# A change to a kernel

A Trainium2 kernel in raw Bass. Each change is traced through the code before it is run; then its result is given, and at the end why.

## The inputs

From the reference program:

~~~python
D_MODEL = 2048
BATCH = 1
SEQ = 256
DEPTH = 1
HEAD_DIM = 64
N_MIX_HEADS = D_MODEL // HEAD_DIM
A_HEADS = 3 * N_MIX_HEADS // 8
B_GROUPS = N_MIX_HEADS // 4
C_HEADS = N_MIX_HEADS - A_HEADS - B_GROUPS
A_WIDTH = A_HEADS * HEAD_DIM
B_WIDTH = B_GROUPS * HEAD_DIM
C_WIDTH = C_HEADS * HEAD_DIM
D_MIX = A_WIDTH + B_WIDTH + C_WIDTH
DILATED_PATTERNS = ((128, 1), (512, 4), (2048, 16))
BLOCK = 128
REL_BUCKETS = 32
REL_MAX_DISTANCE = 2048
CHUNK = 128
W_LORA = 64
A_LORA = 64
G_LORA = 256
C_LORA = W_LORA + A_LORA + G_LORA
C_IN_COLS = 3 * C_WIDTH + C_LORA
RWKV_GN_EPS = 64e-5
MEM_TOKENS = 256
MEM_HEADS = 4
MEM_HEAD_DIM = 128
MEM_INNER = MEM_HEADS * MEM_HEAD_DIM
D_FF = 5632
CONV_WIDTH = 3
IN_COLS = 3 * A_WIDTH + 2 * B_WIDTH + C_IN_COLS
NORM_EPS = 1e-6
NEG_INF = -1e30
DEPTH_2 = 2
GRID_W = 64
CTX_LEN = 256
D_MIX_2 = D_MODEL
D_CONV = D_MIX_2 // 4
D_ATTN = D_MIX_2 // 2
D_POOL = D_MIX_2 // 4
N_HEADS = 8
V_DIM = D_ATTN // N_HEADS
QK_DIM = V_DIM // 2
def setup_inputs(seed=0):
    out = dict(first_inputs(seed))
    for name, value in second_inputs(seed + 1).items():
        if name != "x":
            out[name + "_2"] = value
    return out
def setup_inputs(seed=0):
    import zlib
    import numpy as np
    out = dict(_drawn_inputs(seed))
    spreads = {}
    factors = {'rwkv_a0': 2.91,
     'rwkv_k_k': 38.327,
     'rwkv_ln_bias': 8.0,
     'ffn_conv_b': 6.769,
     'ctx_2': 4.477,
     'c_ctx_2': 2.921,
     'lam_q1_2': 8.0,
     'lam_k1_2': 8.0,
     'lam_q2_2': 64.0,
     'lam_k2_2': 64.0,
     'subln_g_2': 57.28,
     'pool_scale_2': 46.123}
    for name, (base, spread) in spreads.items():
        noise = np.random.default_rng([zlib.crc32(name.encode()), seed]).standard_normal(out[name].shape)
        drawn = base * np.exp(spread * noise) if base else spread * noise
        out[name] = jnp.asarray(drawn.astype(out[name].dtype))
    for name, factor in factors.items():
        out[name] = (out[name] * factor).astype(out[name].dtype)
    return out
~~~

## The kernel

This version passes the check below. Parts that the changes do not touch are left out, as marked.

~~~python
import math
from contextlib import ExitStack
import numpy as np
import concourse.bass as bass
from concourse import mybir
F32 = mybir.dt.float32
ACT = mybir.ActivationFunctionType
ALU = mybir.AluOpType
AX = mybir.AxisListType
P = 128
T = 256
D = 2048
KC = D // P
# ... lines 14 to 17 left out
FT = FF // P
HALF = FT // 2
MEM_HEADS = 4
HEADS2 = 8
SLOTS = 4
SLOT = HALF * P
RMS1_EPS, GN_EPS, RMS2_EPS, LN2_EPS = 1e-6, 64e-5, 1e-5, 1e-5
# ... lines 25 to 30 left out
TILE0, SLAB0 = {}, {}
_t = _s = 0
for _name, _nt, _ns in STAGES:
    TILE0[_name], SLAB0[_name] = _t, _s
# ... lines 35 to 89 left out
def build(nc, d):
    with ExitStack() as ctx:
# ... lines 92 to 94 left out
        arena = ctx.enter_context(nc.sbuf_tensor("arena", [P, SIZE], F32))
        bk = [ctx.enter_context(nc.psum_tensor(f"bank{i}", [P, 512], F32)) for i in range(8)]
        class Area:
            def __init__(self, start, size):
                self.start, self.at, self.end = start, start, start + size
            def take(self, n):
                self.at += n
                assert self.at <= self.end, (self.at, self.end)
                return arena[:, self.at - n:self.at]
        def tiles(ap, n=T):
            return ap.rearrange("p (t n) -> p t n", n=n)
        whole = Area(0, SIZE)
        ring = whole.take(SLOTS * SLOT)
        x_all, h_all, y_all = whole.take(2 * KC * T), whole.take(2 * KC * T), whole.take(2 * KC * T)
        Z_AT = whole.at
        z_all = whole.take(48 * T)
        slot = [ring[:, i * SLOT:(i + 1) * SLOT] for i in range(SLOTS)]
        X, H, Y = ([tiles(a[:, s * KC * T:(s + 1) * KC * T]) for s in range(2)] for a in (x_all, h_all, y_all))
        H2 = h_all.rearrange("p (s t n) -> p t s n", s=2, n=T)
# ... lines 114 to 119 left out
        def vec(name):
            o, n = VOFF[name]
            return vecs[:, o:o + n]
        MOD = whole.take(96 * 2).rearrange("p (t s) -> p t s", s=2)
        lam = whole.take(16)
# ... lines 125 to 127 left out
        w_in_slot = [sem(f"w_in_slot{i}") for i in range(SLOTS)]
        gemm_done, gemm_free = sem("gemm_done"), sem("gemm_free")
# ... lines 130 to 132 left out
        h_ready, y_ready, x_ready = sem("h_ready"), sem("y_ready"), sem("x_ready")
        named = {}
        def S(name):
            if name not in named:
                named[name] = sem(name)
            return named[name]
        class Chain:
# ... lines 140 to 145 left out
            def loop(self, i, per):
                self.base, self.i, self.per, self.n = self.base + self.n, i, per, 0
            def end(self, times):
                assert self.n == self.per, f"{self.n} steps in the loop's body, {self.per} said"
                self.base, self.i, self.n = self.base + self.per * times, None, 0
# ... lines 151 to 161 left out
        def at(view, i):
            if isinstance(i, int):
                return view[:, i, :]
            return view[:, bass.ds(i, 1), :].rearrange("p a n -> p (a n)")
# ... lines 166 to 210 left out
        cv = [f1.take(T) for _ in range(4)]
        gl = [f1.take(T) for _ in range(2)]
        c_rows = h_all[:, KC * T:].rearrange("p (s k) -> p s k", s=2)
        mod_w = [y_all[:, KC * T + n * D:KC * T + (n + 1) * D] for n in range(2)]
        mod_junk = x_all[:, KC * T:KC * T + D]
        macc = f1.take(8)
# ... lines 217 to 227 stand in the diff
        d_p = [hh.take(512) for _ in range(4)]
# ... lines 229 to 238 stand in the diff
            for dst, src in ((kbase, d["k_base"]), (vecs, d["vecs"]), (x_all[:, 0:KC * T], d["xT"])):
                sp.dma_start(dst, src).then_inc(loaded, 16)
            WEIGHTS = {"in1": "w_in", "out1": "w_out", "kv": "w_kv", "q": "w_q", "wo": "w_o",
                       "up": "w_up", "down": "w_down", "in20": "w_in2", "out20": "w_out2", "in21": "w_in2",
# ... lines 243 to 247 left out
            for name, nt, ns in STAGES:
                src, s0, t0 = d[WEIGHTS[name]], SLAB0[name], TILE0[name]
                off = ns if name in ("in21", "out21") else 0
                size = src.shape[2]
                def load(k, at):
                    sp.dma_start(slot[(s0 + k) % SLOTS][:, 0:size],
                                 src[at, :, :].rearrange("a p n -> p (a n)") if not isinstance(at, int) else src[at, :, :]
                                 ).then_inc(w_in_slot[(s0 + k) % SLOTS], 16)
                def one(k):
                    if s0 + k >= SLOTS:
                        sp.wait_ge(gemm_done, used[s0 + k - SLOTS])
# ... lines 259 to 262 left out
                if full >= 2:
                    with sp.Fori(0, full) as i:
                        for j in range(SLOTS):
                            sp.wait_ge(gemm_done, i * (SLOTS * nt // ns if nt != 47 else SLOTS) + used[s0 + j])
# ... lines 267 to 272 left out
            sp.dma_start(d["out"], x_all[:, 0:KC * T]).then_inc(S("stored"), 16)
            sp.wait_ge(S("stored"), 16)
        @block.gpsimd
        def _(pool):
            def load(dst, src, name):
                pool.dma_start(dst, src).then_inc(S(name), 16)
# ... lines 279 to 294 left out
            pool.wait_ge(gemm_done, TILE0["kv"] + TILES["kv"])
# ... lines 296 to 299 left out
            with pool.Fori(0, 47) as i:
                for n in range(2):
                    pool.wait_ge(S("mod_used"), i * 2 + (n + 1))
                    pool.dma_start(mod_w[n], d["w_mod"][bass.ds(i * 2 + (n + 2), 1), :, :].rearrange("a p n -> p (a n)")
                                   ).then_inc(S(f"mod_slot{n}"), 16)
            pool.wait_ge(S("mod_used"), 96)
# ... lines 306 to 315 stand in the diff
            sums, all_sums = [0], [0]
            def colsum(buf, n, width, after=None):
                if all_sums[0]:
                    pe.wait_ge(S("sum_read"), all_sums[0])
                all_sums[0] += 1
                if after:
                    pe.wait_ge(gemm_free, TILE0[after] + TILES[after])
# ... lines 323 to 328 left out
            def gemm(name, rhs, width, chunks=KC, first=0, n=None):
                n = TILES[name] if n is None else n
                t0, s0 = TILE0[name] + first, SLAB0[name] + first
                def tile(j, i):
                    s = s0 + j
                    pe.wait_ge(w_in_slot[s % SLOTS], (i + (s // SLOTS + 1)) * 16)
                    if not (isinstance(i, int) and t0 + 4 * i + j < 2):
                        pe.wait_ge(gemm_free, i * 4 + (t0 + j - 1))
                    w = slot[s % SLOTS]
                    for k in range(chunks):
                        last = mm(bk[(t0 + j) % 2][:, 0:width], w[:, k * P:(k + 1) * P], rhs(k),
                                  start=(k == 0), stop=(k == chunks - 1))
                    last.then_inc(gemm_done, 1)
                if t0 < 2:
                    for j in range(4):
                        tile(j, 0)
                    t0, s0, n = t0 + 4, s0 + 4, n - 4
                turns(pe, n, tile)
# ... lines 347 to 351 left out
            mm(bk[3][:, 0:4], ones, lam[:, 0:4], start=True, stop=True).then_inc(S("lam_mm"), 1)
            colsum(H[0], KC, T)
            pe.wait_ge(h_ready, 1)
# ... lines 355 to 390 left out
            for g in range(8):
                ct, o = g // 2, 64 * (g % 2)
# ... lines 393 to 397 left out
            with pe.Fori(0, C_TILES) as i:
# ... lines 399 to 490 left out
                mm(bk[5][:, 0:T], head_ones, bonus, start=True, stop=True).then_inc(S("rw_yi"), 1)
                pe.wait_ge(S("gn"), i * 2 + 1)
                mm(bk[2][:, 0:T], head_ones, yy, start=True, stop=True).then_inc(S("gn_sum"), 1)
                pe.wait_ge(S("gn"), i * 2 + 2)
                mm(bk[3][:, 0:T], head_ones, tmp, start=True, stop=True).then_inc(S("gn_sum"), 1)
# ... lines 496 to 498 left out
            pe.wait_ge(y_ready, 1)
            gemm("out1", lambda k: Y[0][:, k, :], T)
            pe.wait_ge(h_ready, 2)
# ... lines 502 to 504 left out
            pe.wait_ge(h_ready, 3)
# ... lines 506 to 525 left out
            for n in range(16):
                s = SLAB0["wo"] + n // 4
                pe.wait_ge(w_in_slot[s % SLOTS], 16 * (s // SLOTS + 1))
                pe.wait_ge(gemm_free, TILE0["wo"] + n - 1)
# ... lines 530 to 532 left out
                last.then_inc(gemm_done, 1)
            colsum(H[0], KC, T, "wo")
            colsum(H[0], KC, T)
            pe.wait_ge(h_ready, 4)
            gemm("up", lambda k: H[0][:, k, :], T)
            pe.wait_ge(S("f_act"), FT + 1)
            def down(j, i):
                s = SLAB0["down"] + 2 * j
                pe.wait_ge(gemm_free, i * 2 + (TILE0["down"] + j - 1))
                for half in range(2):
                    pe.wait_ge(w_in_slot[(s + half) % SLOTS], (i + ((s + half) // SLOTS + 1)) * 16)
                    for k in range(HALF):
                        last = mm(bk[(TILE0["down"] + j) % 2][:, 0:T], slot[(s + half) % SLOTS][:, k * P:(k + 1) * P],
                                  Z[:, half * HALF + k, :], start=(half == 0 and k == 0), stop=(half == 1 and k == HALF - 1))
# ... lines 547 to 602 stand in the diff
                w = 512 if layer == 0 else T
                src = X2 if layer == 0 else X[0]
                colsum(src, KC, w)
                colsum(H2 if layer == 0 else H[0], KC, w)
        @block.scalar
        def _(act):
# ... lines 609 to 614 left out
            def root(w=T):
                std()
                f(stat[:, 0:w], stat[:, 0:w], ACT.Sqrt).then_inc(std_ready, 1)
            def evac(name, dst, func=ACT.Copy, width=T, first=0, n=None, squares=None, view=None):
                n = TILES[name] if n is None else n
                t0 = TILE0[name] + first
                def tile(j, i):
                    act.wait_ge(gemm_done, i * 4 + (t0 + j + 1))
                    b = bk[(t0 + j) % 2][:, 0:width]
                    if view:
                        b = b.rearrange("p (s n) -> p s n", n=view)
                    last = f(dst(i * 4 + j), b, func)
                    if squares is not None:
                        last = f(at(squares, i * 4 + j), b, ACT.Square)
                    last.then_inc(gemm_free, 1)
                turns(act, n, tile)
            act.wait_ge(loaded, 48)
            f(h_all[:, 0:KC * T], x_all[:, 0:KC * T], ACT.Square).then_inc(sq_ready, 1)
            act.wait_ge(S("lam_mm"), 1)
            f(lam[:, 4:8], bk[3][:, 0:4], ACT.Exp).then_inc(S("lam_exp"), 1)
            root()
            evac("in1", lambda t: at(Z, t))
            act.wait_ge(gemm_free, TILE0["in1"] + 47)
            act.sem_inc(S("a_out"), 1)
            with act.Fori(0, A_TILES) as i:
                act.copy(at_v, at(Z, i + 2 * A_TILES)).then_inc(S("a_v"), 1)
                act.wait_ge(S("a_vt"), i + 1)
                act.copy(at_vt, bk[4][:, 0:T].rearrange("p (t n) -> p t n", n=P)).then_inc(S("a_vtok"), 1)
# ... lines 643 to 648 left out
                for hd in range(2):
                    act.wait_ge(S("a_pt"), i * 2 + (hd + 1))
                    act.copy(at_pt[hd], bk[5 + hd][:, 0:384]).then_inc(S("a_ptok"), 1)
                act.wait_ge(S("a_o"), i + 1)
                act.copy(at(Y[0], i), bk[7][:, 0:T]).then_inc(S("a_out"), 1)
# ... lines 654 to 702 left out
            f(h_all[:, 0:KC * T], x_all[:, 0:KC * T], ACT.Square).then_inc(sq_ready, 1)
            root()
            evac("q", lambda t: at(Z, t + 24))
            act.wait_ge(gemm_free, TILE0["q"] + 4)
            act.sem_inc(S("c_out"), 1)
            with act.Fori(0, MEM_HEADS) as i:
                act.wait_ge(S("c_out"), i + 1)
                act.copy(c_q, at(Z, i + 24))
                act.copy(c_v, at(Z, i + 20)).then_inc(S("c_stage"), 1)
                act.wait_ge(S("c_vt"), i + 1)
                act.copy(c_vt, bk[3][:, 0:T].rearrange("p (t n) -> p t n", n=P)).then_inc(S("c_vtok"), 1)
                act.wait_ge(S("c_max"), i + 1)
                for t in range(2):
                    last = f(c_p[:, t, :], bk[2][:, t * T:(t + 1) * T], ACT.Exp, scale=P ** -0.5,
                             bias=c_nm[:, t:t + 1], accum_out=c_den[:, t:t + 1])
                last.then_inc(S("c_exp"), 1)
                act.wait_ge(S("c_pt"), i + 1)
                act.copy(c_pt.rearrange("p t n -> p (t n)"), bk[4][:, :]).then_inc(S("c_ptok"), 1)
                act.wait_ge(S("c_o"), i + 1)
                act.copy(at(Y[0], i), bk[5][:, 0:T]).then_inc(S("c_out"), 1)
            for n in range(16):
                act.wait_ge(gemm_done, TILE0["wo"] + n + 1)
                b = bk[(TILE0["wo"] + n) % 2][:, 0:T]
                act.copy(Z[:, n, :], b)
                f(H[0][:, n, :], b, ACT.Square).then_inc(gemm_free, 1)
            root()
            act.wait_ge(x_ready, 2)
            f(h_all[:, 0:KC * T], x_all[:, 0:KC * T], ACT.Square).then_inc(sq_ready, 1)
            root()
            act.wait_ge(S("c_loaded"), 32)
            f(h_all[:, KC * T:], h_all[:, KC * T:], ACT.Silu).then_inc(S("c_silu"), 1)
            convf = vec("convf").rearrange("p (t w) -> p t w", w=4)
            def up(j, i):
                if j == 0:
                    act.wait_ge(S("f_act"), i * 2 + 1)
                act.wait_ge(gemm_done, i * 4 + (TILE0["up"] + j + 1))
# ... lines 739 to 741 left out
                if j % 2:
                    act.wait_ge(gemm_free, i * 4 + (TILE0["up"] + j))
# ... lines 744 to 747 left out
            for layer in range(2):
                name, w = f"in2{layer}", 512 // (layer + 1)
                ns = 2 - layer
                def z_to(o, width):
                    return lambda t: at(Z5[:, :, 0:width], t + o)
                def y_to(o):
                    if ns == 2:
                        return lambda t: (Y2[:, t + o] if isinstance(t, int) else
# ... lines 756 to 801 stand in the diff
                for s in range(ns):
                    last = f(h_all[:, s * KC * T:(s + 1) * KC * T], x_all[:, s * KC * T:(s + 1) * KC * T], ACT.Square)
                last.then_inc(sq_ready, 1)
                root(w)
        @block.vector
        def _(dve):
# ... lines 808 to 810 left out
            def stt(out, in0, scalar, in1, op0=ALU.mult, op1=ALU.mult):
                return v.scalar_tensor_tensor(out, in0, scalar, in1, op0, op1)
            def tt(out, in0, in1, op=ALU.mult):
                return v.tensor_tensor(out, in0, in1, op)
            def ts(out, in0, s1, s2=None, op0=ALU.mult, op1=ALU.add):
                if s2 is None:
                    return v.tensor_scalar(out, in0, s1, None, op0)
                return v.tensor_scalar(out, in0, s1, s2, op0, op1)
            def wait_sum():
                counts["sum"] += 1
                dve.wait_ge(sum_ready, counts["sum"])
            def rstd(n, eps, w=T):
                wait_sum()
                ts(stat[:, 0:w], bk[7][:, 0:w], 1.0 / n, eps).then_inc(var_ready, 1)
                counts["std"] += 1
                dve.wait_ge(std_ready, counts["std"])
# ... lines 827 to 833 stand in the diff
                return last
            def add_norm(src, gain):
                rstd(D, RMS1_EPS)
                step(normed(src, src, gain, KC))
                step(tt(X[0].rearrange("p t n -> p (t n)"), X[0].rearrange("p t n -> p (t n)"),
                        src.rearrange("p t n -> p (t n)"), ALU.add))
                dve.sem_inc(x_ready, 1)
# ... lines 841 to 843 left out
            tt(lam[:, 0:4], vec("lamq"), vec("lamk")).then_inc(S("lam_prod"), 1)
# ... lines 845 to 855 left out
            normed(H[0], X[0], gains(0), KC).then_inc(h_ready, 1)
# ... lines 857 to 863 left out
            dve.sem_inc(S("sgu_masked"), 1)
            dve.wait_ge(S("G_loaded"), 16)
            dve.wait_ge(gemm_free, TILE0["in1"] + 47)
            with dve.Fori(0, A_TILES) as i:
# ... lines 868 to 880 left out
                for hd in range(2):
# ... lines 882 to 885 left out
                    ts(at_s[hd][:, T:T + P], at_s[hd][:, T:T + P], den[:, 0:1]).then_inc(S("a_p"), 1)
# ... lines 887 to 1034 left out
            with dve.Fori(0, MEM_HEADS) as i:
# ... lines 1036 to 1038 left out
                ts(c_nm, c_nm, P ** -0.5).then_inc(S("c_max"), 1)
# ... lines 1040 to 1047 left out
            normed(H[0], X[0], gains(4), KC).then_inc(h_ready, 1)
            convf = vec("convf").rearrange("p (t w) -> p t w", w=4)
            def modulation(j, i):
                dve.wait_ge(S(f"mod_slot{j % 2}"), i * 32 + (16 * (j // 2) + 16))
                for c in range(2):
                    done = S("mod_used" if c else "mod_half")
                    v.scalar_tensor_tensor(mod_junk, mod_w[j % 2], 1.0, c_rows[:, c, :], ALU.mult, ALU.mult,
                                           accum_out=macc[:, 2 * j + c:2 * j + c + 1]).then_inc(done, 1)
# ... lines 1056 to 1060 left out
            def up(j, i):
                dve.wait_ge(S("f_part"), i * 4 + (j + 1))
                par, b = at(convf, i * 4 + j), bk[(TILE0["up"] + j) % 2]
                stt(cv[j][:, 1:T], b[:, 0:T - 1], par[:, 1:2], cv[j][:, 1:T], op1=ALU.add).then_inc(S("f_tap"), 1)
                dve.wait_ge(S("f_tap"), i * 4 + (j + 1))
                stt(cv[j][:, 2:T], b[:, 0:T - 2], par[:, 0:1], cv[j][:, 2:T], op1=ALU.add).then_inc(gemm_free, 1)
                if j % 2:
                    dve.wait_ge(gemm_free, i * 4 + (TILE0["up"] + j + 1))
# ... lines 1069 to 1071 left out
            dve.sem_inc(S("f_act"), 1)
# ... lines 1073 to 1080 left out
            dve.wait_ge(S("ctx_loaded"), 16)
# ... lines 1082 to 1086 left out
            step(modulate(0, 1))
            add_norm(Y[0], gains(5))
            step(modulate(0, 0))
            dve.sem_inc(h_ready, 1)
# ... lines 1091 to 1166 stand in the diff
                for g in range(4):
                    u = pool_u[:, g, 0:ns, :]
                    step(v.tensor_copy(pd[0][:, 0:ns, 8:8 + T], u))
                    a, b = pd
                    for m in range(g + 1):
                        lo, hi = (1, 0) if m == 0 else (2 ** (m - 1), 2 ** (m - 1))
                        e = (1, 2, 4, 8)[m]
# ... lines 1174 to 1180 stand in the diff
                        dve.wait_ge(S("p_mm"), n + 1)
                        step(stt(Y[s][:, 12 + g, :], bk[2][:, 0:T], vec("pscale")[:, 4 * layer + g:4 * layer + g + 1],
                                 Y[s][:, 12 + g, :]))
                    if g < 3:
# ... lines 1185 to 1190 stand in the diff
                        z = Z5[:, t, s * T:(s + 1) * T]
                        gate = MOD[:, layer * 48 + 32 + t:layer * 48 + 33 + t, s]
                        step(ts(z, z, gate))
                        last = stt(X[s][:, t, :], X[s][:, t, :], ALPHA, z, op1=ALU.add)
                    step(last)
                dve.sem_inc(sq_ready, 1)
                wait_sum()
                mean = bk[7][:, 0:w].rearrange("p (s n) -> p s n", n=T)
# ... lines 1199 to 1201 left out
                dve.sem_inc(S("sum_read"), 1)
                dve.sem_inc(S("centred"), 1)
# ... lines 1204 to 1210 left out
                if layer == 0:
                    for s in range(2):
                        step(modulate(1, s))
                    dve.sem_inc(h_ready, 1)
            dve.sem_inc(S("result"), 1)
def tiled(w, chunks):
    k, n = w.shape
# ... lines 1218 to 1223 stand in the diff
    a = {k: np.asarray(v) for k, v in a.items()}
    f = np.float32
    zeros = np.zeros
    lam = lambda x, y: np.concatenate([np.concatenate([a[x], a[y]]).T, zeros((64, 4), f)])
    rw = np.stack([cols(p.reshape(-1)) for p in (
# ... lines 1229 to 1231 left out
    order = np.arange(88).reshape(2, 44).T.reshape(-1)
# ... lines 1233 to 1242 left out
    up = tiled(a["ffn_w_up"][0], KC)[order]
    down = tiled(a["ffn_w_down"][0], FT)
# ... lines 1245 to 1248 left out
    arrays = {
        "vecs": np.concatenate([vecs[n] for n, _ in VECS], 1),
        "xT": act(a["x"][0]), "memT": act(a["mem"][0]), "ctxT": act(a["ctx_2"][0]),
        "w_mod": a["w_mod_2"].transpose(0, 2, 1).reshape(96, P, D),
        "c_rows": np.stack([a["c_2"][0], a["c_ctx_2"]]),
# ... lines 1254 to 1260 stand in the diff
        "pool_w": a["pool_w_2"].transpose(0, 2, 1, 3).reshape(2, P, 4 * P),
        **shape_constants(),
    }
    nc = bacc.Bacc("TRN2", target_bir_lowering=False, num_devices=1)
    d = {}
    for name in arrays:
        arrays[name] = np.ascontiguousarray(arrays[name])
        d[name] = nc.dram_tensor(f"in_{name}", arrays[name].shape, F32, kind="ExternalInput").ap()
# ... lines 1269 to 1274 stand in the diff
    y = r.results[0]["out_x"]
    return y.reshape(P, KC, T).transpose(2, 1, 0).reshape(1, T, D)
~~~

## The check

Each version is built for the chip and then run in the instruction-level simulator with its race detector on. The run must end, and the outputs must be finite and agree with the reference within bounds. A version can fail by a data race, a semaphore race, a deadlock, NaN or inf, wrong values, a read of memory that it has not written, or a refusal by the build. The simulator fills memory that was never written with NaN and refuses most reads of bytes that still belong to an earlier tile.

## Change 1, to the kernel above

~~~diff
--- before.py
+++ after.py
@@ -217,11 +217,12 @@
         b2 = Area(SCR.start, SCR.end - SCR.start)
         pool_u = b2.take(4 * 512).rearrange("p (t s n) -> p t s n", s=2, n=T)
         krope = b2.take(2 * T + P)
+        conv_tap = b2.take(3)
         rope_cos, rope_sin, rope_perm = krope[:, 0:T], krope[:, T:2 * T], krope[:, 2 * T:2 * T + P]
         Z5 = tiles(z_all, 512)
-        hh = Area(SLOTS * SLOT + 2 * KC * T, 2 * KC * T)
-        kpool = tiles(hh.take(4 * T))
-        poolw = tiles(hh.take(4 * P), P)
+        hh = Area(SLOTS * SLOT, 2 * KC * T)
+        kpool = [slot[g][:, KC * P:KC * P + T] for g in range(4)]
+        poolw = [slot[g][:, KC * P + T:KC * P + T + P] for g in range(4)]
         d_q = [hh.take(T) for _ in range(2)]
         d_k, d_v, d_vt = hh.take(512), hh.take(512), tiles(hh.take(512), P)
         D_P_AT = hh.at
@@ -229,10 +230,12 @@
         d_at = tiles(hh.take(1024))
         d_sq, d_t1, d_t2 = hh.take(T), hh.take(T), hh.take(T)
         d_nm, d_den = hh.take(4), hh.take(4)
+        conv_in = tiles(hh.take(4 * 512), 512)
         PADN = T + 16
         pp = Area(D_P_AT, 2048)
         pd = [pp.take(2 * PADN).rearrange("p (s n) -> p s n", s=2) for _ in range(2)]
         pool_d = pp.take(512)
+        CALLS = [[(0, 0, 4, 4, 24), (1, 1, 2, 4, 40)], [(2, 0, 4, 8, 24)]]
         block = ctx.enter_context(nc.Block())
         @block.sync
         def _(sp):
@@ -306,10 +309,20 @@
             load(x_all[:, KC * T:], d["ctxT"], "ctx_loaded")
             pool.wait_ge(S("f_act"), FT + 1)
             load(krope, d["k_rope"], "rope_loaded")
+            pool.wait_ge(gemm_done, TILE0["down"] + 16)
+            for g in range(4):
+                load(kpool[g], d["k_pool"][:, g * T:(g + 1) * T], "pool_loaded")
+                load(poolw[g], d["pool_w"][0, :, g * P:(g + 1) * P], "pool_loaded")
             for layer in range(2):
-                pool.wait_ge(gemm_done, TILE0[f"in2{layer}"] + 56)
-                load(kpool, d["k_pool"].rearrange("p (g n) -> p g n", n=T), "pool_loaded")
-                load(poolw, d["pool_w"][layer].rearrange("p (g n) -> p g n", n=P), "pool_loaded")
+                w = (2 - layer) * KC * T
+                pool.wait_ge(h_ready, 4 + layer)
+                pool.dma_start(d["x_save"][:, 0:w], x_all[:, 0:w]).then_inc(S("x_saved"), 16)
+                pool.wait_ge(S("x_saved"), 16 * (layer + 1))
+                pool.wait_ge(y_ready, 2 + layer)
+                load(x_all[:, 0:w], d["x_save"][:, 0:w], "x_back")
+                if layer == 0:
+                    for g in range(4):
+                        load(poolw[g], d["pool_w"][1, :, g * P:(g + 1) * P], "pool_loaded")
         @block.tensor
         def _(pe):
             mm = nc.tensor.matmul
@@ -547,56 +560,80 @@
                 last.then_inc(gemm_done, 1)
             turns(pe, 16, down, unit=2)
             colsum(H[0], KC, T, "down")
-            def diff_attention(call, s):
-                keys = 4 if s == 0 else 2
-                with pe.Fori(0, HEADS2) as i:
+            def two_heads(i, name, layer, call, s, keys, beside, first):
+                width = 512 // (layer + 1)
+                rhs = (lambda k: H2[:, k]) if layer == 0 else (lambda k: H[0][:, k, :])
+                def projection():
+                    for j in range(beside):
+                        t, sl = TILE0[name] + first + j, SLAB0[name] + first + j
+                        pe.wait_ge(w_in_slot[sl % SLOTS], (i * (beside // SLOTS) + (sl // SLOTS + 1)) * 16)
+                        pe.wait_ge(gemm_free, i * beside + (t - 1))
+                        for k in range(KC):
+                            last = mm(bk[t % 2][:, 0:width], slot[sl % SLOTS][:, k * P:(k + 1) * P], rhs(k),
+                                      start=(k == 0), stop=(k == KC - 1))
+                            if k == KC - 1:
+                                last.then_inc(gemm_done, 1)
+                            if k % 4 == 3:
+                                yield
+                quarters = projection()
+                def beside_it(n):
+                    for _ in range(n * beside // 4):
+                        next(quarters)
+                for hd in range(2):
+                    n = i * 2 + (call * HEADS2 + hd + 1)
+                    pe.wait_ge(S("d_stage"), n)
                     if s == 0:
-                        pe.wait_ge(S("d_stage"), i + (call * HEADS2 + 1))
-                        mm(bk[2][:, 0:T], rope_perm, Z5[:, bass.ds(i, 1), 0:T].rearrange("p a n -> p (a n)"), start=True, stop=True)
-                        mm(bk[2][:, T:2 * T], rope_perm, Z5[:, bass.ds(i + 8, 1), 0:T].rearrange("p a n -> p (a n)"),
-                           start=True, stop=True).then_inc(S("d_rot"), 1)
-                    pe.wait_ge(S("d_stage"), i + (call * HEADS2 + 1))
+                        for half, z in ((0, 0), (T, 8)):
+                            last = mm(bk[2][:, half:half + T], rope_perm,
+                                      Z5[:, bass.ds(i * 2 + (hd + z), 1), 0:T].rearrange("p a n -> p (a n)"),
+                                      start=True, stop=True)
+                        last.then_inc(S("d_rot"), 1)
                     for t in range(keys):
                         last = nc.tensor.transpose(bk[3][:, t * P:(t + 1) * P], d_v[:, t * P:(t + 1) * P], ident)
                     last.then_inc(S("d_vt"), 1)
-                    pe.wait_ge(S("d_q"), i + (call * HEADS2 + 1))
+                    beside_it(2)
+                    pe.wait_ge(S("d_q"), n)
                     for comp in range(2):
                         for qt in range(2):
                             last = mm(bk[4 + 2 * comp + qt][:, 0:keys * P], d_q[comp][:, qt * P:(qt + 1) * P],
                                       d_k[:, 0:keys * P], start=True, stop=True)
                     last.then_inc(S("d_s"), 1)
-                    pe.wait_ge(S("d_a"), i + (call * HEADS2 + 1))
-                    pe.wait_ge(S("d_vtok"), i + (call * HEADS2 + 1))
+                    beside_it(3)
+                    pe.wait_ge(S("d_a"), n)
+                    pe.wait_ge(S("d_vtok"), n)
                     for kt in range(keys):
                         for qt in range(2):
                             last = nc.tensor.transpose(bk[2 + kt // 2][:, (kt % 2) * T + qt * P:(kt % 2) * T + (qt + 1) * P],
                                                        d_p[qt][:, kt * P:(kt + 1) * P], ident)
                     last.then_inc(S("d_at"), 1)
-                    pe.wait_ge(S("d_attok"), i + (call * HEADS2 + 1))
+                    beside_it(1)
+                    pe.wait_ge(S("d_attok"), n)
                     for kt in range(keys):
                         last = mm(bk[6][:, 0:T], d_vt[:, kt, :], d_at[:, kt, :], start=(kt == 0), stop=(kt == keys - 1))
                     last.then_inc(S("d_o"), 1)
-                    pe.wait_ge(S("d_osq"), i + (call * HEADS2 + 1))
+                    beside_it(1)
+                    pe.wait_ge(S("d_osq"), n)
                     mm(bk[7][:, 0:T], ones, d_sq, start=True, stop=True).then_inc(S("d_ss"), 1)
+                    beside_it(1)
+                assert next(quarters, None) is None
             for layer in range(2):
                 name = f"in2{layer}"
-                pe.wait_ge(h_ready, 5 + layer)
+                pe.wait_ge(h_ready, 4 + layer)
                 if layer == 0:
-                    gemm(name, lambda k: H2[:, k], 512)
+                    gemm(name, lambda k: H2[:, k], 512, n=24)
                 else:
-                    gemm(name, lambda k: H[0][:, k, :], T, n=24)
-                    gemm(name, lambda k: H2[:, k], 512, first=24, n=16)
-                    gemm(name, lambda k: H[0][:, k, :], T, first=40, n=16)
+                    gemm(name, lambda k: H[0][:, k, :], T, n=8)
+                    gemm(name, lambda k: H2[:, k], 512, first=8, n=16)
                 pe.wait_ge(S("rope_loaded"), 16)
-                diff_attention(2 * layer, 0)
-                if layer == 0:
-                    diff_attention(1, 1)
-                pe.wait_ge(S("pool_loaded"), 32 * (layer + 1))
+                for call in CALLS[layer]:
+                    with pe.Fori(0, HEADS2 // 2) as i:
+                        two_heads(i, name, layer, *call)
+                pe.wait_ge(S("pool_loaded"), 128 + 64 * layer)
                 for g in range(4):
                     for s in range(2 - layer):
                         n = g * (2 - layer) + s + 8 * layer
                         pe.wait_ge(S("p_diff"), n + 1)
-                        mm(bk[2][:, 0:T], poolw[:, g, :], pool_d[:, s * T:(s + 1) * T], start=True, stop=True
+                        mm(bk[2][:, 0:T], poolw[g], pool_d[:, s * T:(s + 1) * T], start=True, stop=True
                            ).then_inc(S("p_mm"), 1)
                 pe.wait_ge(y_ready, 2 + layer)
                 gemm(f"out2{layer}", (lambda k: Y2[:, k]) if layer == 0 else (lambda k: Y[0][:, k, :]), 512 if layer == 0 else T)
@@ -756,46 +793,61 @@
                                           Y2[:, bass.ds(t + o, 1)].rearrange("p a s n -> p (a s) n"))
                     return lambda t: at(Y[0], t + o)
                 vw = T if ns == 2 else None
-                evac(name, z_to(0, w), width=w, n=12)
-                evac(name, z_to(12, w), ACT.Silu, width=w, first=12, n=4)
-                act.wait_ge(S("conv_done"), layer + 1)
-                evac(name, z_to(0, w), width=w, first=16, n=8)
-                evac(name, z_to(8, 512), width=512, first=24, n=16)
-                evac(name, y_to(4), ACT.Silu, width=w, first=40, n=8, view=vw)
-                if layer == 0:
-                    evac(name, lambda t: pool_u[:, t], width=w, first=48, n=4, view=T)
-                else:
-                    evac(name, lambda t: pool_u[:, t, 0, :], width=w, first=48, n=4)
-                evac(name, y_to(12), ACT.Silu, width=w, first=52, n=4, view=vw)
-                act.wait_ge(gemm_free, TILE0[name] + 56)
-                act.wait_ge(gemm_done, TILE0[name] + 56)
-                for call, s in (((0, 0), (1, 1)) if layer == 0 else ((2, 0),)):
-                    keys = 4 if s == 0 else 2
-                    with act.Fori(0, HEADS2) as i:
-                        o = call * HEADS2
-                        act.wait_ge(S("d_y"), i + (o + 1))
-                        if s == 0:
-                            act.copy(d_v, at(Z5, i + 16))
-                            act.copy(d_k[:, T:512], at(Z5[:, :, T:512], i + 8)).then_inc(S("d_stage"), 1)
-                        else:
-                            act.copy(d_v[:, 0:T], at(Z5[:, :, T:512], i + 16))
-                            act.copy(d_k[:, 0:T], at(Z5[:, :, T:512], i + 8)).then_inc(S("d_stage"), 1)
-                        act.wait_ge(S("d_vt"), i + (o + 1))
-                        act.copy(d_vt[:, 0:keys], bk[3][:, 0:keys * P].rearrange("p (t n) -> p t n", n=P)
-                                 ).then_inc(S("d_vtok"), 1)
-                        act.wait_ge(S("d_max"), i + (o + 1))
-                        for n in range(4):
-                            last = f(d_p[n][:, 0:keys * P], bk[4 + n][:, 0:keys * P], ACT.Exp, scale=0.125,
-                                     bias=d_nm[:, n:n + 1], accum_out=d_den[:, n:n + 1])
-                        last.then_inc(S("d_exp"), 1)
-                        act.wait_ge(S("d_at"), i + (o + 1))
-                        for b in range(keys // 2):
-                            last = act.copy(d_at[:, 2 * b:2 * b + 2].rearrange("p t n -> p (t n)"), bk[2 + b][:, :])
-                        last.then_inc(S("d_attok"), 1)
-                        act.wait_ge(S("d_o"), i + (o + 1))
-                        f(d_sq, bk[6][:, 0:T], ACT.Square).then_inc(S("d_osq"), 1)
-                        act.wait_ge(S("d_var"), i + (o + 1))
-                        f(d_t1, d_t1, ACT.Sqrt).then_inc(S("d_std"), 1)
+                evac(name, z_to(0, w), width=w, n=8)
+                evac(name, z_to(8, 512), width=512, first=8, n=16)
+                act.wait_ge(gemm_free, TILE0[name] + 24)
+                act.wait_ge(S("x_saved"), 16 * (layer + 1))
+                def beside(i, j, per, first):
+                    t = TILE0[name] + first + j
+                    act.wait_ge(gemm_done, i * per + (t + 1))
+                    b = bk[t % 2][:, 0:w]
+                    if per == 4 and first == 40:
+                        j += 4
+                    if j < 2:
+                        f(y_to(4)(i * 2 + j), b.rearrange("p (s n) -> p s n", n=T) if vw else b, ACT.Silu).then_inc(gemm_free, 1)
+                    elif j == 2:
+                        dst = pool_u.rearrange("p t s n -> p t (s n)")[:, :, 0:w]
+                        act.copy(at(dst, i), b).then_inc(gemm_free, 1)
+                    elif j == 3:
+                        f(y_to(12)(i), b.rearrange("p (s n) -> p s n", n=T) if vw else b, ACT.Silu).then_inc(gemm_free, 1)
+                    else:
+                        if j == 4:
+                            act.wait_ge(S("conv_done"), i + (4 * layer + 1))
+                        f(conv_in[:, j - 4, 0:w], b, ACT.Silu if j == 7 else ACT.Copy).then_inc(gemm_free, 1)
+                for call, s, keys, per, first in CALLS[layer]:
+                    with act.Fori(0, HEADS2 // 2) as i:
+                        for hd in range(2):
+                            n = i * 2 + (call * HEADS2 + hd + 1)
+                            t0 = hd * per // 2
+                            act.wait_ge(S("d_y"), n)
+                            if s == 0:
+                                act.copy(d_v, at(Z5, i * 2 + (16 + hd)))
+                                act.copy(d_k[:, T:512], at(Z5[:, :, T:512], i * 2 + (8 + hd))).then_inc(S("d_stage"), 1)
+                            else:
+                                act.copy(d_v[:, 0:T], at(Z5[:, :, T:512], i * 2 + (16 + hd)))
+                                act.copy(d_k[:, 0:T], at(Z5[:, :, T:512], i * 2 + (8 + hd))).then_inc(S("d_stage"), 1)
+                            act.wait_ge(S("d_vt"), n)
+                            act.copy(d_vt[:, 0:keys], bk[3][:, 0:keys * P].rearrange("p (t n) -> p t n", n=P)
+                                     ).then_inc(S("d_vtok"), 1)
+                            if per == 8:
+                                beside(i, t0, per, first)
+                            act.wait_ge(S("d_max"), n)
+                            for m in range(4):
+                                last = f(d_p[m][:, 0:keys * P], bk[4 + m][:, 0:keys * P], ACT.Exp, scale=0.125,
+                                         bias=d_nm[:, m:m + 1], accum_out=d_den[:, m:m + 1])
+                            last.then_inc(S("d_exp"), 1)
+                            beside(i, t0 + (1 if per == 8 else 0), per, first)
+                            act.wait_ge(S("d_at"), n)
+                            for b in range(keys // 2):
+                                last = act.copy(d_at[:, 2 * b:2 * b + 2].rearrange("p t n -> p (t n)"), bk[2 + b][:, :])
+                            last.then_inc(S("d_attok"), 1)
+                            if per == 8:
+                                beside(i, t0 + 2, per, first)
+                            act.wait_ge(S("d_o"), n)
+                            f(d_sq, bk[6][:, 0:T], ACT.Square).then_inc(S("d_osq"), 1)
+                            act.wait_ge(S("d_var"), n)
+                            f(d_t1, d_t1, ACT.Sqrt).then_inc(S("d_std"), 1)
+                            beside(i, t0 + per // 2 - 1, per, first)
                 name = f"out2{layer}"
                 evac(name, z_to(0, w), width=w)
                 act.wait_ge(S("centred"), layer + 1)
@@ -827,7 +879,8 @@
                 dve.sem_inc(S("sum_read"), 1)
                 step(v.reciprocal(stat[:, 0:w], stat[:, 0:w]))
             def spread(ap, times):
-                return ap.rearrange("p (a n) -> p a n", a=1).to_broadcast([P, times, ap.shape[1]])
+                one = ap.rearrange("p (a n) -> p a n", a=1)
+                return one.to_broadcast([P, times, ap.shape[1]]) if times > 1 else one
             def normed(dst, src, gain, n):
                 for k in range(n):
                     last = stt(dst[:, k, :], src[:, k, :], gain[:, k:k + 1], stat[:, 0:T])
@@ -1091,76 +1144,83 @@
             for layer in range(2):
                 ns, w = 2 - layer, 512 // (layer + 1)
                 name = f"in2{layer}"
-                dve.wait_ge(gemm_free, TILE0[name] + 16)
-                u, bb, c, g = (Z5[:, 4 * n:4 * n + 4, 0:w] for n in range(4))
-                conv2 = vec("conv2")[:, 12 * layer:12 * layer + 12]
-                step(tt(c, c, u))
-                for ct in range(4):
-                    last = ts(u[:, ct], c[:, ct], conv2[:, 4 + ct:5 + ct])
-                step(last)
-                for ct in range(4):
-                    us, vs = (a[:, ct].rearrange("p (s n) -> p s n", n=T) for a in (u, c))
-                    step(stt(us[:, :, 1:T], vs[:, :, 0:T - 1], conv2[:, ct:ct + 1], us[:, :, 1:T], op1=ALU.add))
-                    step(stt(us[:, :, 0:T - 1], vs[:, :, 1:T], conv2[:, 8 + ct:9 + ct], us[:, :, 0:T - 1], op1=ALU.add))
-                step(tt(bb, bb, g))
-                for s in range(ns):
-                    last = tt(Y[s][:, 0:4], u[:, :, s * T:(s + 1) * T], bb[:, :, s * T:(s + 1) * T])
-                last.then_inc(S("conv_done"), 1)
-                dve.wait_ge(gemm_free, TILE0[name] + 56)
-                dve.wait_ge(gemm_done, TILE0[name] + 56)
+                conv2 = vec("conv2")[:, 12 * layer:12 * layer + 12].rearrange("p (k c) -> p c k", c=4)
+                def convolve(i):
+                    u, c, b, g = (conv_in[:, m, 0:w] for m in range(4))
+                    tap = conv_tap
+                    step(v.tensor_copy(tap, at(conv2, i)))
+                    step(tt(c, c, u))
+                    step(ts(u, c, tap[:, 1:2]))
+                    us, cs_ = (a.rearrange("p (s n) -> p s n", n=T) for a in (u, c))
+                    step(stt(us[:, :, 1:T], cs_[:, :, 0:T - 1], tap[:, 0:1], us[:, :, 1:T], op1=ALU.add))
+                    step(stt(us[:, :, 0:T - 1], cs_[:, :, 1:T], tap[:, 2:3], us[:, :, 0:T - 1], op1=ALU.add))
+                    step(tt(b, b, g))
+                    for s in range(ns):
+                        last = tt(at(Y[s], i), u[:, s * T:(s + 1) * T], b[:, s * T:(s + 1) * T])
+                    last.then_inc(S("conv_done"), 1)
+                dve.wait_ge(gemm_free, TILE0[name] + 24)
+                dve.wait_ge(S("x_saved"), 16 * (layer + 1))
                 for hd in range(2):
                     last = v.memset(d_q[hd], 0.0)
                 step(last)
                 dve.wait_ge(S("rope_loaded"), 16)
                 if layer == 0:
                     dve.sem_inc(S("d_y"), 1)
-                for call, s in (((0, 0), (1, 1)) if layer == 0 else ((2, 0),)):
-                    keys = 4 if s == 0 else 2
-                    o = call * HEADS2
-                    with dve.Fori(0, HEADS2) as i:
-                        step.loop(i, 12 if s == 0 else 7)
-                        if s == 0:
-                            ro = 0 if call == 0 else HEADS2
-                            q, k = at(Z5[:, :, 0:T], i), at(Z5[:, :, 0:T], i + 8)
-                            dve.wait_ge(S("d_rot"), i + (ro + 1))
-                            tt(d_t1, q, rope_cos)
-                            step(tt(d_t2, bk[2][:, 0:T], rope_sin))
-                            step(tt(d_t1, d_t1, d_t2, ALU.add))
-                            v.tensor_copy(d_q[0][0:64, :], d_t1[0:64, :])
-                            step(v.tensor_copy(d_q[1][64:P, :], d_t1[64:P, :]))
-                            tt(d_t1, k, rope_cos)
-                            step(tt(d_t2, bk[2][:, T:2 * T], rope_sin))
-                            step(tt(d_k[:, 0:T], d_t1, d_t2, ALU.add))
-                            dve.sem_inc(S("d_q"), 1)
-                        else:
-                            q = at(Z5[:, :, T:2 * T], i)
-                            v.tensor_copy(d_q[0][0:64, :], q[0:64, :])
-                            v.tensor_copy(d_q[1][64:P, :], q[64:P, :]).then_inc(S("d_q"), 1)
-                        dve.wait_ge(S("d_s"), i + (o + 1))
-                        for n in range(4):
-                            last = v.reduce_max(d_nm[:, n:n + 1], bk[4 + n][:, 0:keys * P], AX.X, negate=True)
-                        step(last)
-                        ts(d_nm, d_nm, 0.125).then_inc(S("d_max"), 1)
-                        dve.wait_ge(S("d_exp"), i + (o + 1))
-                        step(v.reciprocal(d_den, d_den))
-                        step(ts(d_den[:, 2:4], d_den[:, 2:4], lam[:, 10 + layer:11 + layer]))
-                        for qt in range(2):
-                            last = ts(d_p[qt][:, 0:keys * P], d_p[qt][:, 0:keys * P], d_den[:, qt:qt + 1])
-                        step(last)
-                        for qt in range(2):
-                            last = stt(d_p[qt][:, 0:keys * P], d_p[2 + qt][:, 0:keys * P], d_den[:, 2 + qt:3 + qt],
-                                       d_p[qt][:, 0:keys * P], op1=ALU.add)
-                        last.then_inc(S("d_a"), 1)
-                        dve.wait_ge(S("d_ss"), i + (o + 1))
-                        ts(d_t1, bk[7][:, 0:T], 1.0 / P, RMS2_EPS).then_inc(S("d_var"), 1)
-                        dve.wait_ge(S("d_std"), i + (o + 1))
-                        step(v.reciprocal(d_t1, d_t1))
-                        step(tt(d_t1, bk[6][:, 0:T], d_t1))
-                        y = at(Y[s], i + 4)
-                        step(stt(y, d_t1, vec("subln")[:, layer:layer + 1], y))
-                        dve.sem_inc(S("d_y"), 1)
-                    step.end(HEADS2)
-                dve.wait_ge(S("pool_loaded"), 32 * (layer + 1))
+                    dve.sem_inc(S("conv_done"), 1)
+                for call, s, keys, per, first in CALLS[layer]:
+                    with dve.Fori(0, HEADS2 // 2) as i:
+                        step.loop(i, 24 + (6 if per == 8 else 0) if s == 0 else 14 + 6)
+                        for hd in range(2):
+                            n = i * 2 + (call * HEADS2 + hd + 1)
+                            if s == 0:
+                                rot = i * 2 + ((0 if call == 0 else HEADS2) + hd + 1)
+                                q, k = at(Z5[:, :, 0:T], i * 2 + hd), at(Z5[:, :, 0:T], i * 2 + (8 + hd))
+                                dve.wait_ge(S("d_rot"), rot)
+                                tt(d_t1, q, rope_cos)
+                                step(tt(d_t2, bk[2][:, 0:T], rope_sin))
+                                step(tt(d_t1, d_t1, d_t2, ALU.add))
+                                v.tensor_copy(d_q[0][0:64, :], d_t1[0:64, :])
+                                step(v.tensor_copy(d_q[1][64:P, :], d_t1[64:P, :]))
+                                tt(d_t1, k, rope_cos)
+                                step(tt(d_t2, bk[2][:, T:2 * T], rope_sin))
+                                step(tt(d_k[:, 0:T], d_t1, d_t2, ALU.add))
+                                dve.sem_inc(S("d_q"), 1)
+                            else:
+                                q = at(Z5[:, :, T:2 * T], i * 2 + hd)
+                                v.tensor_copy(d_q[0][0:64, :], q[0:64, :])
+                                v.tensor_copy(d_q[1][64:P, :], q[64:P, :]).then_inc(S("d_q"), 1)
+                            dve.wait_ge(S("d_s"), n)
+                            for m in range(4):
+                                last = v.reduce_max(d_nm[:, m:m + 1], bk[4 + m][:, 0:keys * P], AX.X, negate=True)
+                            step(last)
+                            ts(d_nm, d_nm, 0.125).then_inc(S("d_max"), 1)
+                            dve.wait_ge(S("d_exp"), n)
+                            step(v.reciprocal(d_den, d_den))
+                            step(ts(d_den[:, 2:4], d_den[:, 2:4], lam[:, 10 + layer:11 + layer]))
+                            for qt in range(2):
+                                last = ts(d_p[qt][:, 0:keys * P], d_p[qt][:, 0:keys * P], d_den[:, qt:qt + 1])
+                            step(last)
+                            for qt in range(2):
+                                last = stt(d_p[qt][:, 0:keys * P], d_p[2 + qt][:, 0:keys * P], d_den[:, 2 + qt:3 + qt],
+                                           d_p[qt][:, 0:keys * P], op1=ALU.add)
+                            last.then_inc(S("d_a"), 1)
+                            dve.wait_ge(S("d_ss"), n)
+                            ts(d_t1, bk[7][:, 0:T], 1.0 / P, RMS2_EPS).then_inc(S("d_var"), 1)
+                            dve.wait_ge(S("d_std"), n)
+                            step(v.reciprocal(d_t1, d_t1))
+                            step(tt(d_t1, bk[6][:, 0:T], d_t1))
+                            if s == 0:
+                                dve.wait_ge(gemm_free, i * per + (TILE0[name] + first + hd + 1))
+                            y = at(Y[s], i * 2 + (4 + hd))
+                            step(stt(y, d_t1, vec("subln")[:, layer:layer + 1], y))
+                            dve.sem_inc(S("d_y"), 1)
+                        if per == 8 or s == 1:
+                            dve.wait_ge(gemm_free, i * per + (TILE0[name] + first + per))
+                            convolve(i)
+                    step.end(HEADS2 // 2)
+                dve.wait_ge(S("conv_done"), 4 * (layer + 1) + 1)
+                dve.wait_ge(gemm_free, TILE0[name] + 56)
+                dve.wait_ge(S("pool_loaded"), 128 + 64 * layer)
                 for a in pd:
                     last = v.memset(a[:, 0:ns], 0.0)
                 step(last)
@@ -1174,7 +1234,7 @@
                         step(tt(b[:, 0:ns, e:PADN - e], a[:, 0:ns, e - lo:PADN - e - lo], a[:, 0:ns, e + hi:PADN - e + hi], ALU.add))
                         a, b = b, a
                     mean = a[:, 0:ns, 8:8 + T]
-                    step(tt(mean, mean, kpool[:, g:g + 1, :].to_broadcast([P, ns, T])))
+                    step(tt(mean, mean, spread(kpool[g], ns)))
                     for s in range(ns):
                         n = g * ns + s + 8 * layer
                         tt(pool_d[:, s * T:(s + 1) * T], mean[:, s], u[:, s], ALU.subtract).then_inc(S("p_diff"), 1)
@@ -1185,6 +1245,7 @@
                         v.memset(pd[0][:, 0:ns, 0:8], 0.0)
                         step(v.memset(pd[0][:, 0:ns, 8 + T:], 0.0))
                 dve.sem_inc(y_ready, 1)
+                dve.wait_ge(S("x_back"), 16 * (layer + 1))
                 for t in range(KC):
                     dve.wait_ge(gemm_free, TILE0[f"out2{layer}"] + t + 1)
                     for s in range(ns):
@@ -1218,6 +1279,11 @@
     return np.ascontiguousarray(w.reshape(chunks, P, n // P, P).transpose(2, 1, 0, 3).reshape(n // P, P, chunks * P))
 def cols(v):
     return v.reshape(-1, P).T
+def in2_order():
+    qkv = list(range(16, 40))
+    gates = [[40 + 2 * p, 41 + 2 * p, 48 + p, 52 + p] for p in range(4)]
+    conv = [[p, 8 + p, 4 + p, 12 + p] for p in range(4)]
+    return [qkv + sum(gates, []) + sum(conv, []), qkv + sum((g + c for g, c in zip(gates, conv)), [])]
 def kernel(**a):
     import concourse.bacc as bacc
     from concourse.bass_utils import run_bass_kernel_spmd as run
@@ -1254,7 +1320,7 @@
         "w_in": tiled(a["w_in"][0], KC), "w_out": tiled(a["w_out"][0], KC), "w_kv": tiled(a["mem_wkv"][0], KC),
         "w_q": tiled(a["mem_wq"][0], KC), "w_o": o.reshape(4, 4, P, 512).transpose(0, 2, 1, 3).reshape(4, P, 2048),
         "w_up": up, "w_down": down.reshape(16, P, 2, SLOT).transpose(0, 2, 1, 3).reshape(32, P, SLOT),
-        "w_in2": np.concatenate([tiled(w, KC) for w in a["w_in_2"]]),
+        "w_in2": np.concatenate([tiled(w, KC)[o] for w, o in zip(a["w_in_2"], in2_order())]),
         "w_out2": np.concatenate([tiled(w, KC) for w in a["w_out_2"]]),
         "ups": np.concatenate([wa, gup], 2).reshape(P, C_TILES * 3 * P),
         "sgu_w": a["sgu_w"][0].transpose(2, 0, 1).reshape(P, 8 * P), "sgu_b": a["sgu_b"][0],
@@ -1269,6 +1335,7 @@
     d["sgu_w"] = d["sgu_w"].rearrange("p (g n) -> p g n", n=P)
     d["ups"] = d["ups"].rearrange("p (g n) -> p g n", n=3 * P)
     d["skew"] = nc.dram_tensor("skew", (A_HEADS * P * 384,), F32, kind="Internal").ap()
+    d["x_save"] = nc.dram_tensor("x_save", (P, 2 * KC * T), F32, kind="Internal").ap()
     d["out"] = nc.dram_tensor("out_x", (P, KC * T), F32, kind="ExternalOutput").ap()
     build(nc, d)
     r = run(nc, [{f"in_{n}": v for n, v in arrays.items()}], core_ids=[0])
~~~

### Trace

1. Inventory, in the diff's order.
- Areas: `conv_tap` is added to `b2`; `hh` moves from `h_all` to `x_all`; `kpool` and `poolw` move to the slot tails; `conv_in` and `CALLS` are new.
- gpsimd: eight `pool_loaded` loads after down; then per layer a wait on `h_ready`, a save to `x_save`, and a reload on `x_back`.
- PE: `two_heads` interleaves projection tiles with attention; the wait before in2 becomes `pe.wait_ge(h_ready, 4 + layer)`.
- ACT: `beside` evacuates the projection tiles inside the attention loop.
- DVE: `convolve` runs per channel tile; attention takes two heads per trip; `spread` takes `times` of 1; a wait on `x_back` is added.
- Host: `in2_order` permutes the weight tiles; `x_save` is a DRAM tensor.

2. Space of `hh` (8192 floats). `d_q` 512, `d_k`/`d_v`/`d_vt` 1536, `d_p` 2048, `d_at` 1024, `d_sq`/`d_t1`/`d_t2` 768, `d_nm`/`d_den` 8, `conv_in` 2048: total 7944, which fits. `pp` holds 1088 + 512 = 1600 of 2048.

3. Slot tails. SLOT = 22·128 = 2816. `kpool[g]` covers 2048..2304 and `poolw[g]` covers 2304..2432. in2 and out2 rows are 2048 wide, so their loads write only 0:2048. The down stage fills whole slots, but `pool.wait_ge(gemm_done, TILE0["down"] + 16)` puts the pool loads after its last matmul. Closed.

4. `pool_loaded`. Eight loads give 128, four more give 192 = 128 + 64. The second set follows `y_ready` 2, which DVE raises only after its 128 wait and the last `p_mm`; so the old `poolw` has been read by then. Closed.

5. Tile counts. Layer 0: 24 plain, then four trips of 4 from tile 24, then four of 4 from tile 40, to 56. Layer 1: 8 + 16 plain, then four trips of 8, to 56. `projection` yields four times a tile. With `beside` 4 one head takes 2+3+1+1+1 = 8 yields and two heads 16 = 4·4; with 8 it is 32. The final `next(quarters, None)` then finds the end. The host orders have 24 + 16 + 16 entries and agree with `beside` on ACT: two gates, a pool input, a pool gate, then u, c, b, g.

6. DVE step counts. One s=0 head has 5 rope steps, 1 for the maxima, 3 for the denominators, 3 at the end: 12. Two heads make 24, and `convolve` adds tap copy, c·u, centre tap, two shifted taps and b·g: 6. For s=1, 7·2 + 6 = 20. Both agree with `step.loop`.

7. `conv_done`. It starts at 1; ACT waits `i + 1` in layer 0 and `i + 5` in layer 1, after four convolutions. The last trip waits 8 and the final value is 9, which DVE's `4 * (layer + 1) + 1` covers. Closed.

8. `h_ready`. Does `4 + layer` still stand for finished inputs? The PE stream waits for 1 before in1, for 2 and 3 later, and has `pe.wait_ge(h_ready, 4)` immediately before `gemm("up", ...)`. The fourth increment is `normed(H[0], X[0], gains(4), KC).then_inc(h_ready, 1)`. After up, DVE runs `step(modulate(0, 1))`, `add_norm(Y[0], gains(5))`, `step(modulate(0, 0))`, then `dve.sem_inc(h_ready, 1)`: the fifth. The removed line waited `5 + layer`, so 5 meant that increment, and 6 the one after `modulate(1, s)`.

9. In layer 0 the new PE wait is for 4. PE already passed a wait for 4 before up, and nothing printed clears the semaphore, so the wait holds nothing back. In layer 1 it is for 5, which layer 0 needed. Both waits are one short.

10. Does another wait order tile 0 of in20 after the modulation? PE's stream is: down tiles, `colsum(H[0], KC, T, "down")`, then `gemm("in20", H2[:, k], 512, n=24)`. Tile 0 waits for `w_in_slot`, raised by weight DMAs, and for `gemm_free` at TILE0["in20"] − 1, raised by the evacuation of the next-to-last down tile at the latest. Neither involves DVE's modulation. The rope wait comes after these 24 tiles. So tile 0 may read `H2`, both streams, as soon as the column sum is issued.

11. What DVE does then: `add_norm` calls `rstd`, which waits for that same column sum, then for ACT's root; it normalises Y and adds it to X[0]; only then does `modulate(0, 0)` write H[0]. PE's matmuls over H[0] meanwhile read the squares left by the down evacuation's column sum. The write and the reads have no semaphore between them. The Trainium skill's architecture page states that engines run in parallel and synchronise only through semaphores, so issue order on PE orders nothing against DVE.

12. The same count stands on gpsimd: `pool.wait_ge(h_ready, 4 + layer)` before the DMA from `x_all` to `x_save`. It passes once down's matmuls are done and the rope and pool loads are issued. The DMA reads X[0] while `add_norm` adds into X[0] on DVE. A second unordered pair. ACT and DVE then take `x_saved` as leave to overwrite `x_all` with scratch; in DVE's stream the overwrite at least follows `add_norm`, but the saved copy may be the old X. The same holds in layer 1, where 5 is already reached while layer 0's output norm still writes X.

13. Could unseen lines close it? Lines 1082 to 1086 are left out, but they lie in DVE's own block and cannot hold PE's reads behind a later DVE write. Lines 1204 to 1210 concern layer 0's end. The PE lines between up and in20 are printed.

14. Remaining places. The reload waits for `y_ready` 2 + layer, after DVE's last pool step, and `dve.wait_ge(S("x_back"), 16 * (layer + 1))` precedes the residual update; layer 1 needs only X[0], which `w` covers. `pd` reuses the `d_p` bytes after the last attention trip. `conv_tap` is written from `vecs` before its read, with a step between. Nothing there comes sooner than step 10.

15. Weighing. The unordered H accesses exist on every schedule, since the wait on 4 is already spent, and the X save is a second such pair. Wrong values would follow too, because in20 multiplies stale H, but the race detector meets the overlapping accesses first. No cycle of waits appears. The forecast is a data race between the in20 matmuls or the `x_save` DMA and DVE's writes of H and X.

Verdict before the run: it fails with a data race (chance of passing: 3 in 100).

### Result

The version failed with a data race.

~~~text
RaceCondition: Single-core race (core 0)
READ(arena) without proper synchronization with prior op WRITE(arena) that updates ctx_loaded to 16, but this READ only waited on ctx_loaded >= 0. Both are SDMA packets (numbered per (queue, engine) ring, over the whole run, in the order their producers registered them): prior is packets on SWDGE queue 0 (qPoolDynamic) engines 0,1,2,3,4,5,6,7,8,9,10,11,12,13,14,15 (#113 on engine 0); current is packets on SWDGE queue 0 (qPoolDynamic) engines 0,1,2,3,4,5,6,7,8,9,10,11,12,13,14,15 (#123 on engine 0): same ring (engine 0), but no packet from #113 up to (not including) #123 carries DMB, and a bit  [cut]
Prior Instruction I-597 :  PL DMACopy wait:S[mod_used]>=96 out=[dt.float32@arena_set+15360:[[53200, 128], [1, 4096]]] in=[dt.float32@in_ctxT_set:[[4096, 128], [1, 4096]]] queue=qPoolDynamic mode=Copy oob_is_err=True cce_op=AluOpType.bypass single_packet=False ant_dge_precooked=False  update:S[ctx_loaded]+=16
Current Instruction I-610 :  PL DMACopy wait:S[h_ready]>=4 out=[dt.float32@x_save_set:[[8192, 128], [1, 8192]]] in=[dt.float32@arena_set+11264:[[53200, 128], [1, 8192]]] queue=qPoolDynamic mode=Copy oob_is_err=True cce_op=AluOpType.bypass single_packet=False ant_dge_precooked=False  update:S[x_saved]+=16
~~~

## Trying a fix

Steps 9 and 12 found it. I-610, the `x_save` copy, waits only `h_ready>=4`; the unordered write reported is I-597, loading `ctxT` into X[1], at 15360 = 11264 + 4096. The message is cut after "a bit". Both new waits need `5 + layer`.

~~~diff
--- before.py
+++ after.py
@@ -316,5 +316,5 @@
             for layer in range(2):
                 w = (2 - layer) * KC * T
-                pool.wait_ge(h_ready, 4 + layer)
+                pool.wait_ge(h_ready, 5 + layer)
                 pool.dma_start(d["x_save"][:, 0:w], x_all[:, 0:w]).then_inc(S("x_saved"), 16)
                 pool.wait_ge(S("x_saved"), 16 * (layer + 1))
@@ -619,5 +619,5 @@
             for layer in range(2):
                 name = f"in2{layer}"
-                pe.wait_ge(h_ready, 4 + layer)
+                pe.wait_ge(h_ready, 5 + layer)
                 if layer == 0:
                     gemm(name, lambda k: H2[:, k], 512, n=24)
~~~

The fifth increment follows DVE's `ctx_loaded` wait, `add_norm` and both modulations; the sixth follows layer 0's norm. The save then reads finished X, and in20 reads finished H. No cycle arises: neither increment needs in2 of its own layer or its save. The later attention and reload paths have not been reached by this run and could hide another fault, but the printed counts match, so a pass is likely. Chance of passing: 86 in 100.

The patched version passed the check.

The pass confirms that `5 + layer` at both waits leaves no fault that the check sees; it was not run on a chip. It cures the fault and gives up no part of the change, only the overlap that was the race. No run tested the PE hunk alone. "Steps 9 and 12 found it" is too wide: step 12 paired the save with DVE's writes of X[0], not with the ctx load of X[1].

## Why change 1 failed

The deciding rule is the Trainium skill's DMA page: a DMA that reads what an earlier one wrote must wait on its completion semaphore, and a shared ring gives no order. The fifth `h_ready` increment supplies that wait through DVE's `dve.wait_ge(S("ctx_loaded"), 16)`, which comes after the fourth.

The old kernel had no save, and its PE waited `5 + layer`.

Results on a chip can be wrong: a saved X[0] without `add_norm`'s sum may later be reloaded, and in20 may read H before modulation. How often the ctx bytes themselves would be stale there is not run.

The trace in hindsight. The forecast of a data race was right. Steps 8, 9 and 12 decided it: the save passes on a fourth `h_ready` that is already spent. The reported pair was only partly reached, since steps 12 and 15 set the save against DVE's writes, while the reported write is the ctx DMA into the other half of `x_all`. Step 11's account of H[0] as holding down's squares leans on evacuation lines left out. PE's `4 + layer` is mended in the patched version too; no run reported an H pair, so that race was never shown by itself.

To carry over. When a new DMA reads a buffer, list every earlier writer of its full range, DMAs and engines alike. For each one find a wait on its completion (for an engine's compute an explicit drain serves too), made directly or through another engine's increment, and count which increment of a shared counter stands for it.
